# A change to a kernel

A Trainium2 kernel in Tile. Each change is traced through the code before it is run; then its result is given, and at the end why.

## The inputs

From the reference program:

~~~python
D_MODEL = 1024
BATCH = 1
SEQ = 256
DEPTH = 2
GRID_W = 64
CTX_LEN = 256
HEAD_DIM = 64
Q_BLOCK = 128
ROPE_THETA = 10000.0
NORM_EPS = 1e-6
GQA_HEADS = 8
GQA_KV_HEADS = 2
RET_HEADS = 4
RET_DK = HEAD_DIM
RET_DV = 2 * HEAD_DIM
RET_CHUNK = 128
DIFF_HEADS = D_MODEL // (2 * HEAD_DIM)
DIFF_DV = 2 * HEAD_DIM
A_Q = GQA_HEADS * HEAD_DIM
A_KV = GQA_KV_HEADS * HEAD_DIM
B_QK = RET_HEADS * RET_DK
B_V = RET_HEADS * RET_DV
EVEN_IN = A_Q + 2 * A_KV + 2 * B_QK + 2 * B_V
EVEN_MIX = A_Q + B_V
C_QK = 2 * DIFF_HEADS * HEAD_DIM
C_V = DIFF_HEADS * DIFF_DV
ODD_IN = 2 * C_QK + C_V
ODD_MIX = C_V
PEER_HEADS = 8
PEER_NKEYS = 128
PEER_EXPERTS = PEER_NKEYS * PEER_NKEYS
PEER_DKEY = 256
PEER_DHALF = PEER_DKEY // 2
PEER_TOPK = 16
PEER_BLOCK = 128
N_EVEN = (DEPTH + 1) // 2
N_ODD = DEPTH // 2
kernel_name = "hybrid_gqa_retention_diffattn_peer_dit"
_drawn_inputs = setup_inputs
def setup_inputs(seed: int = 0) -> dict:
    key = jax.random.key(seed)
    ks = jax.random.split(key, 24)
    f32 = jnp.float32
    def nrm(k, shape, scale):
        return jax.random.normal(k, shape, f32) * scale
    ret_base = jnp.log(-jnp.log1p(-jnp.exp2(-5.0 - jnp.arange(RET_HEADS, dtype=f32))))
    return {
        "x": nrm(ks[0], (BATCH, SEQ, D_MODEL), 1.0),
        "c": nrm(ks[1], (BATCH, D_MODEL), 1.0),
        "ctx": nrm(ks[2], (BATCH, CTX_LEN, D_MODEL), 1.0),
        "c_ctx": nrm(ks[3], (D_MODEL,), 1.0),
        "ada_w": nrm(ks[4], (DEPTH, D_MODEL, 6 * D_MODEL), 0.5 * D_MODEL ** -0.5),
        "ada_b": nrm(ks[5], (DEPTH, 6 * D_MODEL), 0.01),
        "norm1_g": 1.0 + nrm(ks[6], (DEPTH, D_MODEL), 0.02),
        "norm2_g": 1.0 + nrm(ks[7], (DEPTH, D_MODEL), 0.02),
        "ev_w_in": nrm(ks[8], (N_EVEN, D_MODEL, EVEN_IN), D_MODEL ** -0.5),
        "ev_w_out": nrm(ks[9], (N_EVEN, EVEN_MIX, D_MODEL), EVEN_MIX ** -0.5),
        "gqa_q_norm_g": 1.0 + nrm(ks[10], (N_EVEN, HEAD_DIM), 0.02),
        "gqa_k_norm_g": 1.0 + nrm(ks[11], (N_EVEN, HEAD_DIM), 0.02),
        "ret_log_rate": ret_base[None, None, :] + nrm(ks[12], (N_EVEN, 2, RET_HEADS), 0.05),
        "od_w_in": nrm(ks[13], (N_ODD, D_MODEL, ODD_IN), D_MODEL ** -0.5),
        "od_w_out": nrm(ks[14], (N_ODD, ODD_MIX, D_MODEL), ODD_MIX ** -0.5),
        "diff_lambda": nrm(ks[15], (N_ODD, 4, HEAD_DIM), 0.1),
        "diff_subln_g": 1.0 + nrm(ks[16], (N_ODD, DIFF_DV), 0.02),
        "peer_w_q": nrm(ks[17], (DEPTH, D_MODEL, PEER_HEADS * PEER_DKEY), D_MODEL ** -0.5),
        "peer_keys": nrm(ks[18], (DEPTH, PEER_HEADS, 2, PEER_NKEYS, PEER_DHALF), PEER_DHALF ** -0.5),
        "peer_u": nrm(ks[19], (DEPTH, PEER_EXPERTS, D_MODEL), D_MODEL ** -0.5),
        "peer_v": nrm(ks[20], (DEPTH, PEER_EXPERTS, D_MODEL), 0.5),
        "final_g": 1.0 + nrm(ks[21], (D_MODEL,), 0.02),
    }
def setup_inputs(seed=0):
    import zlib
    import numpy as np
    out = dict(_drawn_inputs(seed))
    spreads = {}
    factors = {'norm1_g': 4.419,
     'norm2_g': 3.103,
     'gqa_q_norm_g': 8.0,
     'gqa_k_norm_g': 8.0,
     'diff_subln_g': 8.0,
     'final_g': 2.751}
    for name, (base, spread) in spreads.items():
        noise = np.random.default_rng([zlib.crc32(name.encode()), seed]).standard_normal(out[name].shape)
        drawn = base * np.exp(spread * noise) if base else spread * noise
        out[name] = __import__('jax').numpy.asarray(drawn.astype(out[name].dtype))
    for name, factor in factors.items():
        out[name] = (out[name] * factor).astype(out[name].dtype)
    return out
~~~

## The kernel

This version passes the check below. Parts that the changes do not touch are left out, as marked.

~~~python
import math
from contextlib import ExitStack, contextmanager
import concourse.bass as bass
import concourse.tile as tile
from concourse import mybir
from concourse._compat import with_exitstack
F32 = mybir.dt.float32
F32R = mybir.dt.float32r
BF16 = mybir.dt.bfloat16
I32 = mybir.dt.int32
U32 = mybir.dt.uint32
AF = mybir.ActivationFunctionType
OP = mybir.AluOpType
AX = mybir.AxisListType
PSUM = bass.MemoryType.PSUM
D = 1024
T = 256
KD = 8
EPS = 1e-6
NEXP = 16384
LAM_INIT = 0.8 - 0.6 * math.exp(-0.3)
KB, VB, GB = 896, 128, 640
# ... lines 23 to 28 stand in the diff
NSTAGE, NHOT, NWS = 2, (5, 8), (2, 8)
GRATE, GTAIL = 2.2, 1.3
ACTQ, POOLQ = (0,), (1, 2, 3)
@with_exitstack
def backbone(ctx: ExitStack, tc: tile.TileContext, x, cx, ccT, ada_w, ada_b, n1g, n2g, ev_in, ev_out,
             gq, gk, rlr, od_in, od_out, dlam, dsub, w_q, keysT, u_tab, v_tab, u_t, fin_g,
             ident_h, rope_c, rope_s, rel_h, iota128_h, idec_h, out):
    nc = tc.nc
    const = ctx.enter_context(tc.tile_pool(name="const", bufs=1))
    dram = ctx.enter_context(tc.tile_pool(name="dram", bufs=2, space=bass.MemoryType.DRAM))
    P, last = {}, {}
    @contextmanager
    def pools(**sizes):
        with ExitStack() as st:
            for name, bufs in sizes.items():
                P[name] = st.enter_context(tc.tile_pool(name=name, bufs=bufs))
            yield
    @contextmanager
    def banks(mm_bufs, tr_bufs):
        with tc.tile_pool(name="ps", bufs=mm_bufs, space=PSUM) as P["ps"], tc.tile_pool(name="pt", bufs=tr_bufs, space=PSUM) as P["pt"]:
            yield
    def t4(shape, name, dt=F32):
        return P["b4"].tile(shape, dt, tag="t4", name=name)
    def t2(shape, name, dt=F32):
        return P["b2"].tile(shape, dt, tag="t2", name=name)
    def sm(shape, tag, bufs=None):
        return P["small"].tile(shape, F32, tag=tag, name=tag, bufs=bufs)
    def wk(shape, tag, dt=F32, bufs=None):
        return P["work"].tile(shape, dt, tag=tag, name=tag, bufs=bufs)
    def mm(shape, name):
        return P["ps"].tile(shape, F32, tag="mm", name=name)
    def tr(shape, name):
        return P["pt"].tile(shape, F32, tag="tr", name=name)
# ... lines 62 to 67 left out
    silu_c = load("silu_c", [128, KD, 32], ccT)
    nc.scalar.activation(silu_c, silu_c, AF.Silu)
    X = [None] * 4
    xs = ctx.enter_context(ExitStack())
    xd = dram.tile([4, 128, D], F32, name="xd", bufs=1)
    def place_X(n, src=None):
        xp = xs.enter_context(tc.tile_pool(name="xp", bufs=1, side="right"))
        for tk in range(n):
            X[tk] = xp.tile([128, D], F32, tag=f"X{tk}", name=f"X{tk}")
            if src is not None:
                nc.sync.dma_start(X[tk], src[tk])
    def spill_X(n):
        for tk in range(n):
# ... lines 81 to 87 left out
    for s, src in ((1, cx), (0, x)):
        for i in range(2):
            nc.scalar.dma_start(X[2 * s + i], src[i * 128:(i + 1) * 128, :])
# ... lines 91 to 95 left out
    def late(w):
        def get(name, shape, src):
            C[name] = load(name, shape, src, nc.sync)
        with tc.issue_after(w.ins):
            C["rel"] = t2([128, 4, 128], "rel")
            nc.sync.dma_start(C["rel"], rel_h)
            C["idec"] = t2([128, 2, 128], "idec")
# ... lines 103 to 116 left out
    def split(hi, lo, src, eng=None):
        nc.scalar.copy(hi, src)
        (eng or nc.vector).tensor_tensor(lo, src, hi.bitcast(F32), op=OP.subtract)
        return hi, lo
    def wload(src, kn, nn):
        w = P["wp"].tile([128, kn, nn], F32, tag="w", name="w", bufs=NW)
        last["w"] = nc.sync.dma_start(w, src.rearrange("(k p) n -> p k n", p=128))
        return w
    def wsplit(src, kn, nn, eng=None):
        w = wload(src, kn, nn)
        return split(P["wp"].tile([128, kn, nn], F32R, tag="wh", name="wh"), P["wp"].tile([128, kn, nn], F32R, tag="wl", name="wl"), w, eng)
# ... lines 128 to 133 left out
    def in_order():
        traced = nc.cur_bb.bb.instructions
        n = len(traced)
        yield
        for i in traced[n:]:
            if i.engine in tail:
                tc.add_manual_dep(i, tail[i.engine].name, mybir.DependencyInfo(mybir.DependencyClass.NoSync, mybir.DependencyReason.DATA),
# ... lines 141 to 154 stand in the diff
            w = wload(ada_w[l, k * 128:(k + 1) * 128, g * D:(g + 1) * D], 1, D)
            for c in range(4):
                nc.tensor.matmul(p[32 * c:32 * c + 32], silu_c[:, k, :], w[:, 0, c * 256:(c + 1) * 256], start=k == 0, stop=k == KD - 1,
                                 tile_position=(0, 32 * c))
            yield
        rows = sm([128, 256], "mrow", 2)
# ... lines 161 to 164 left out
        t = d[g] = const.tile([128, KD, 2], F32, tag=f"mod{l}{g}", name=f"mod{l}{g}")
        for j in range(2):
            nc.vector.tensor_add(t[:, j:KD:2, :], q[:, j, :, 0:2], bcol[:, l, g, j:KD:2, None].to_broadcast([128, 4, 2]))
# ... lines 168 to 170 left out
    def row_bcast(t, cols, s, psum, diag):
        for n in range(2):
            p = psum([128, 4, 128], "bc_ps")
            for k in range(4):
                dg = diag()
                nc.vector.tensor_scalar(dg, ident, cols[:, 4 * n + k, s:s + 1], None, op0=OP.mult)
                nc.tensor.matmul(p[:, k, :], ones, dg, start=True, stop=True)
            nc.scalar.copy(t[:, n * 512:(n + 1) * 512].rearrange("p (k d) -> p k d", k=4), p)
        return t
    def affine(sh, sc, ncol, l, tag):
        A = const.tile([128, 2, KD], F32, tag=tag + "A", name=tag + "A")
# ... lines 182 to 184 left out
    def norm_T(streams, aff, hi, lo, half, order={}, then=None):
        A, B = aff
        xn = {}
        for s in streams:
            ss, rs = sm([128, 2], "ss"), sm([128, 2], "rs")
            xn[s] = [t4([128, D], "xn") for _ in range(2)]
            for i in range(2):
                nc.scalar.activation(xn[s][i], X[2 * s + i], AF.Square, accum_out=ss[:, i:i + 1])
            rstd(rs, ss, D, 2)
            for i in range(2):
                nc.vector.tensor_scalar(xn[s][i], X[2 * s + i], rs[:, i:i + 1], None, op0=OP.mult)
        for k2 in range(4):
            for s in streams:
                c = slice(s * T, (s + 1) * T)
                h = half([128, 2, T], "h32")
                p = tr([128, 2, T], "h_ps")
                for a in range(2):
                    k = 2 * k2 + a
                    for n, i in enumerate(order.get(s, (0, 1))):
                        nc.tensor.transpose(p[:, a, n * 128:(n + 1) * 128], xn[s][i][:, k * 128:(k + 1) * 128], ident)
                k = 2 * k2
                nc.scalar.activation(h[:, 0, :], p[:, 0, :], AF.Identity, scale=A[:, s, k:k + 1], bias=B[:, k, s:s + 1])
                nc.vector.tensor_scalar(h[:, 1, :], p[:, 1, :], A[:, s, k + 1:k + 2], B[:, k + 1, s:s + 1], op0=OP.mult, op1=OP.add)
                split(hi[:, k:k + 2, c], lo[:, k:k + 2, c], h)
                if then:
                    then(s, k2, h)
    def project(hi, lo, w, n0, n1, step, tiles, evac, fill=iter(()), nfill=2):
        for c0 in range(n0, n1, step):
            Z = [mm([128, step], "z_ps") for _ in tiles]
            for kk in range(4):
                whi, wlo = wsplit(w[kk * 256:(kk + 1) * 256, c0:c0 + step], 2, step)
                for p, (tk, t0) in zip(Z, tiles):
                    for k in range(2):
                        lh, ll = hi[:, 2 * kk + k, t0:t0 + 128], lo[:, 2 * kk + k, t0:t0 + 128]
                        nc.tensor.matmul(p, lh, whi[:, k, :], start=kk + k == 0, stop=False)
                        nc.tensor.matmul(p, lh, wlo[:, k, :], start=False, stop=False)
                        nc.tensor.matmul(p, ll, whi[:, k, :], start=False, stop=2 * kk + k == KD - 1)
                for _ in range(nfill):
                    next(fill, None)
            for p, (tk, t0) in zip(Z, tiles):
                evac(tk, c0 - n0, p)
    def to_tiles(dst, n):
# ... lines 227 to 238 stand in the diff
        for n0 in range(0, n, 640):
            nn = min(640, n - n0)
            nh = nn // 64
            t = t4([128, nn], "ropet")
            src = zz[:, n0:n0 + nn]
# ... lines 244 to 246 left out
            for b in range(2):
                for e in range(2):
                    nc.vector.tensor_mul(t5[:, :, b, e, :], s5[:, :, b, 1 - e, :],
                                         S[:, None, b, e, :].to_broadcast([128, nh, 16]))
            z3 = src.rearrange("p (h d) -> p h d", d=64)
            nc.vector.tensor_mul(z3, z3, C["ropeC"][:, i:i + 1, :].to_broadcast([128, nh, 64]))
# ... lines 253 to 262 stand in the diff
        def squares():
            v["ss"], v["rs"] = sm([128, 4], "ss4"), sm([128, 4], "rs4")
            for hs, o in srcs:
                for a, h in enumerate(range(4)[hs]):
                    nc.scalar.activation(r[:, h, :], o[:, a, :], AF.Square, accum_out=v["ss"][:, h:h + 1])
        def root():
            rstd(v["rs"], v["ss"], 128, 4)
        def scale():
            for hs, o in srcs:
                n = len(range(4)[hs])
                nc.vector.tensor_mul(r[:, hs, :], o, v["rs"][:, hs, None].to_broadcast([128, n, 128]))
        return squares, root, scale
    kdec = const.tile([128, 2, 4], F32, name="kdec")
    gam = const.tile([128, 2, 2], F32, name="gam")
    def decay_tables(DT, decF):
        rel, idec, lg = C["rel"], C["idec"], C["lg"]
        nc.scalar.activation(lg, lg, AF.Exp)
# ... lines 280 to 283 left out
        e = t2([128, 2, 128], "dec_e")
        for h in range(4):
            for d in range(2):
                nc.scalar.activation(e[:, d, :], rel[:, d, :], AF.Exp, scale=lg[:, d, h:h + 1])
# ... lines 288 to 290 left out
        for d in range(2):
            for p in range(2):
                nc.scalar.activation(decF[:, d, p, :], idec[:, d, :], AF.Exp, scale=lp[:, d, p:p + 1])
# ... lines 294 to 296 left out
        for d in range(2):
            nc.scalar.activation(kdec[:, d, :], lg[:, d, :], AF.Exp, scale=col[:, 1 - d:2 - d])
        nc.vector.tensor_scalar(kdec, kdec, 0.125, None, op0=OP.mult)
        nc.scalar.activation(gam, lp, AF.Exp, scale=128.0)
    def even_mixer(mod, fill):
        hi, lo = (P["hT"].tile([128, KD, 512], F32R, tag=n, name=n) for n in ("hi", "lo"))
        aff1 = affine(mod[0], mod[1], n1c, 0, "a1")
        norm_T((1, 0), aff1, hi, lo, t2)
        DT, decF = wk([128, 4, 128], "DT"), wk([128, 2, 2, 128], "decF")
# ... lines 306 to 312 stand in the diff
            sq = t4([128, 640], "sq")
            nc.scalar.activation(sq, zz[:, 0:640], AF.Square)
            nc.vector.tensor_reduce(ss, sq.rearrange("p (h d) -> p h d", d=64), axis=AX.X, op=OP.add)
            rstd(rs, ss, 64, 10)
            z3 = zz[:, 0:640].rearrange("p (h d) -> p h d", d=64)
            nc.vector.tensor_mul(z3, z3, rs[:, :, None].to_broadcast([128, 10, 64]))
            nc.vector.tensor_mul(z3[:, 0:8], z3[:, 0:8], C["gq"][:, None, :].to_broadcast([128, 8, 64]))
            nc.vector.tensor_mul(z3[:, 8:10], z3[:, 8:10], C["gk"][:, None, :].to_broadcast([128, 2, 64]))
            if tk < 2:
                rope(zz, tk, 1152)
            col = lambda j: zz[:, j * 128:(j + 1) * 128]
            zT[tk] = P["z"].tile([128, 8, 128], F32, tag="zT", name="zT", bufs=4)
# ... lines 325 to 341 stand in the diff
            t = wk([128, 2, 128], "st", bufs=4)
            nc.vector.tensor_mul(t, prev, gam[:, d, :, None].to_broadcast([128, 2, 128]))
            nc.vector.tensor_add(t, t, kv[tk][:, d])
            return t
        def softmax_units(tk):
            first = 2 if tk >= 2 else 0
            nt = 4 - first
            ts = slice(tk * 128, (tk + 1) * 128)
            o = []
            def unit(heads):
                nh = len(heads)
                v = {}
                def scores():
                    v["s"] = mm([128, nh, nt * 128], "s_ps")
                    for n, (j, g) in enumerate(heads):
                        b = slice(g * 64, g * 64 + 64)
                        nc.tensor.matmul(v["s"][:, n, :], zT[tk][b, j, :], kaT[b, first * 128:], start=True, stop=True)
                def exps():
                    v["p"] = t2([128, nh, nt * 128], "prob")
                    v["sum"] = softmax_exp(v["p"], v["s"], nh)
                def scale():
# ... lines 363 to 365 left out
                def turn():
                    v["t"] = transposed([v["p"][:, n, c * 128:(c + 1) * 128] for n in range(nh) for c in range(nt)])
                def keep():
                    v["pT"] = t2([128, nh, nt, 128], "pT")
                    nc.scalar.copy(v["pT"].rearrange("p n c q -> p (n c) q"), v["t"])
                def values():
                    if not o:
                        o.append(mm([128, 4, 128], "o_ps"))
                    for n, (j, g) in enumerate(heads):
                        for c in range(nt):
                            nc.tensor.matmul(o[0][g * 64:g * 64 + 64, j, :], zv[first + c][:, g * 64:g * 64 + 64], v["pT"][:, n, c, :],
# ... lines 377 to 383 stand in the diff
        def retention_unit(tk, states):
            v = {}
            ts = slice(tk * 128, (tk + 1) * 128)
            def scores():
                v["qd"] = []
# ... lines 389 to 395 stand in the diff
                    for e in range(2):
                        b = slice(e * 64, e * 64 + 64)
                        nc.tensor.matmul(v["s"][e][:, a, :], zT[tk][b, 6 + a, :], zT[tk][b, 4 + a, :], start=True, stop=True)
            def decay():
                v["c"] = t2([128, 4, 128], "sc")
                for e in range(2):
                    nc.vector.tensor_mul(v["c"][:, 2 * e:2 * e + 2], v["s"][e], DT[:, 2 * e:2 * e + 2])
            def values():
                v["o"] = [mm([128, 2, 128], "ro_ps") for _ in range(2)]
                for e in range(2):
                    b = slice(e * 64, e * 64 + 64)
                    for a in range(2):
                        v0 = VB + (2 * a + e) * 128
                        nc.tensor.matmul(v["o"][e][:, a, :], v["c"][:, 2 * e + a, :], zv[tk][:, v0:v0 + 128], start=True, stop=False)
                        for n, (q, st) in enumerate(v["qd"]):
                            nc.tensor.matmul(v["o"][e][:, a, :], q[b, a, :], st[b, a, :], start=False, stop=n == len(v["qd"]) - 1)
            def squares():
                v["r"] = t2([128, 4, 128], "ret")
                v["n"] = head_norm(v["r"], [(slice(e, 4, 2), v["o"][e]) for e in range(2)])
# ... lines 415 to 446 stand in the diff
        lam2 = sm([128, 2], "lam2", 1)
        for a in range(2):
            nc.vector.scalar_tensor_tensor(lam4[:, 2 * a, :], lam4[:, 2 * a, :], 1.0, lam4[:, 2 * a + 1, :], op0=OP.mult,
                                           op1=OP.mult, accum_out=lam2[:, a:a + 1])
        nc.scalar.activation(lam2, lam2, AF.Exp)
# ... lines 452 to 454 left out
        hi, lo = (P["hT"].tile([128, KD, 512], F32R, tag=n, name=n) for n in ("hi", "lo"))
        aff1 = affine(mod[0], mod[1], n1c, 1, "b1")
        tiles = [(tk, tk * 128) for tk in (0, 1, 2, 3)]
        kT = P["z"].tile([128, KD, 512], F32, tag="kT", name="kT", bufs=1)
        qT = P["z"].tile([128, KD, T], F32, tag="qT", name="qT", bufs=1)
        qq, kk = ({tk: P["z"].tile([128, D], F32, tag="kq", name=n, bufs=4) for tk, _ in tl} for n, tl in (("qq", tiles[:2]), ("kk", tiles)))
        vv = {tk: P["z"].tile([128, D], F32, tag="vv", name="vv", bufs=4) for tk, _ in tiles}
        def heads_T(dst, tk, src):
            if tk < 2:
                rope(src, tk, D)
# ... lines 465 to 493 stand in the diff
                def combine():
                    p, rc = v["p"], v["sum"]
                    nc.vector.reciprocal(rc, rc)
                    nc.vector.tensor_mul(rc[:, 1:2], rc[:, 1:2], nlam)
                    nc.vector.tensor_scalar(p[:, 0, :], p[:, 0, :], rc[:, 0:1], None, op0=OP.mult)
                    nc.vector.scalar_tensor_tensor(p[:, 0, :], p[:, 1, :], rc[:, 1:2], p[:, 0, :], op0=OP.mult, op1=OP.add)
                def turn():
                    v["t"] = transposed([v["p"][:, 0, c * 128:(c + 1) * 128] for c in range(4)])
                def keep():
                    v["pT"] = t2([128, 4, 128], "pT1")
# ... lines 504 to 510 stand in the diff
                    v["r"] = t2([128, 4, 128], "ret1")
                    v["n"] = head_norm(v["r"], [(slice(0, 4), o[0])])
                    v["n"][0]()
                def gain():
                    v["n"][2]()
                    nc.vector.tensor_mul(v["r"], v["r"], C["subg"][:, None, :].to_broadcast([128, 4, 128]))
                def turn_out():
                    v["t"] = transposed([v["r"][:, n, :] for n in range(4)])
                def finish():
                    split(cat[0][:, j0:j0 + 4, ts], cat[1][:, j0:j0 + 4, ts], v["t"])
# ... lines 521 to 530 stand in the diff
        nc.vector.match_replace(out=src, in_to_replace=vals[:, 0:8], in_values=src, imm_value=NEG)
        nc.vector.max(vals[:, 8:16], src)
        nc.vector.max_index(idx[:, 8:16], vals[:, 8:16], src)
    def route_heads(r, m, ix, ixb, i12, gate):
        hs = slice(4 * r, 4 * r + 4)
        nc.vector.tensor_copy(ixb[:, :, hs], ix[:, :, hs])
        cand = wk([128, 2, 4, 112], "cand")
        for i in range(2):
            nc.vector.tensor_tensor(cand[:, i, :, 0:64].rearrange("p h (a b) -> p h a b", a=4),
                                    m[:, i, hs, 0, 0:4, None].to_broadcast([128, 4, 4, 16]),
                                    m[:, i, hs, 1, None, :].to_broadcast([128, 4, 4, 16]), op=OP.add)
            nc.vector.tensor_tensor(cand[:, i, :, 64:112].rearrange("p h (a b) -> p h a b", a=12),
                                    m[:, i, hs, 0, 4:16, None].to_broadcast([128, 4, 12, 4]),
                                    m[:, i, hs, 1, None, 0:4].to_broadcast([128, 4, 12, 4]), op=OP.add)
# ... lines 545 to 561 left out
        nc.vector.tensor_mul(rk, rk, far[:, None, :].to_broadcast([128, 2, 128]))
        nc.vector.tensor_add(rk, rk, abf[:, :, 0, :])
        for a in range(2):
            oh = wk([128, 128, 16], "oh", BF16)
            nc.vector.tensor_tensor(oh, rk[:, a, :, None].to_broadcast([128, 128, 16]),
                                    C["iota16"][:, None, :].to_broadcast([128, 128, 16]), op=OP.is_equal)
            for i in range(2):
                o4 = oh[:, i * 64:(i + 1) * 64].rearrange("p (h k) n -> p h k n", h=4)
                nc.vector.tensor_mul(o4, o4, ixb[:, i, hs, a, None, :].to_broadcast([128, 4, 16, 16]))
# ... lines 571 to 576 left out
        nc.vector.tensor_sub(g, b3, b3[:, :, 0:1].to_broadcast([128, 8, 16]))
        nc.scalar.activation(g, g, AF.Exp)
        gs = sm([128, 8], "gs")
        nc.vector.tensor_reduce(gs, g, axis=AX.X, op=OP.add)
# ... lines 581 to 583 left out
    def peer_route(l, hi, lo, streams, order, done):
# ... lines 585 to 588 left out
                    wk([128, 2, 2, 128], f"i12{s}"), P["gate"].tile([128, 2, 128], F32, tag=f"gate{s}", name=f"gate{s}"))
        for n in range(8):
# ... lines 591 to 595 left out
                w = P["wp"].tile([128, 2, 256], F32, tag="w", name="w", bufs=NWQ)
                nc.sync.dma_start(w, w_q[l, n, :, 2 * kk:2 * kk + 2, :])
                whi, wlo = split(*(P["wp"].tile([128, 2, 256], F32R, tag=t, name=t, bufs=NWS[l]) for t in ("wh", "wl")), w, eng)
# ... lines 599 to 605 left out
            qT = t4([128, 2, n_t], "qT")
# ... lines 607 to 651 left out
    def dense_experts(l, slots, hi, lo, tiles, g2, upools, rows=None):
        nt = len(slots)
        ntok, ntc = nt * 128, nt * 8
        R, up, ub, ab, vb, ab_stack = upools
        ur, us, ps, act, vr, vs, ws = ({} for _ in range(7))
# ... lines 657 to 663 left out
        def mm_u(e):
            if e < 128:
                uh, ul = us.pop(e)
                p = ps[e] = up.tile([128, ntok], F32, tag="u", name="u_ps")
                for k in range(KD):
                    nc.tensor.matmul(p, uh[:, k, :], hi[:, k, 0:ntok], start=k == 0, stop=False)
                    nc.tensor.matmul(p, uh[:, k, :], lo[:, k, 0:ntok], start=False, stop=False)
                    nc.tensor.matmul(p, ul[:, k, :], hi[:, k, 0:ntok], start=False, stop=k == KD - 1)
        def gelu(e):
            if e < 128:
                act[e] = ab.tile([128, ntok], F32, tag="act", name="act", bufs=R + 1)
                nc.scalar.activation(act[e], ps.pop(e), AF.Gelu)
        with ExitStack() as st:
            wb = st.enter_context(tc.tile_pool(name="wb", bufs=2))
            def load_v(e):
                if e < 128:
                    vr[e] = vb.tile([128, D], F32, tag="t4", name="vr")
                    nc.sync.dma_start(vr[e], v_tab[l * NEXP + e * 128:l * NEXP + (e + 1) * 128, :])
            def split_v(e):
                if e < 128:
                    vs[e] = split(*(vb.tile([128, D], F32R, tag="t4", name=n) for n in ("vh", "vl")), vr.pop(e))
            gd = dram.tile([ntc, 128, 128, 16], F32, tag=f"gd{l}", name=f"gd{l}", bufs=1)
            with tc.tile_pool(name="stage", bufs=1) as sp, tc.tile_pool(name="gps", bufs=4, space=PSUM) as gps:
                stage = {}
                def group(j, c, q):
                    t, v = c * 16 + q * 4, {}
                    i1, i2, gt = (slots[j][:, n, t:t + 4, None].to_broadcast([128, 4, 128]) for n in range(3))
                    one = [slots[j][:, :, t + a:t + a + 1] for a in range(4)]
                    iota = C["iota128"][:, None, :].to_broadcast([128, 4, 128])
                    def find():
                        v["o"] = o1, o2 = [sp.tile([128, 4, 128], F32, tag=n, name=n, bufs=NHOT[l]) for n in ("o1", "o2")]
                        if q in ACTQ:
                            for a in range(4):
                                nc.scalar.activation(o2[:, a, :], C["iota128"], AF.Abs, scale=-1.0, bias=one[a][:, 1])
                        else:
                            nc.vector.tensor_tensor(o2, iota, i2, op=OP.is_equal)
                        if q in POOLQ:
                            nc.vector.tensor_tensor(o1, iota, i1, op=OP.is_equal)
                        else:
                            for a in range(4):
                                nc.vector.tensor_scalar(o1[:, a, :], C["iota128"], one[a][:, 0], one[a][:, 2], op0=OP.is_equal, op1=OP.mult)
                    def weigh():
                        o1, o2 = v["o"]
                        if q in ACTQ:
                            nc.scalar.activation(o2, o2, AF.Relu, scale=-1.0, bias=1.0)
                        if q in POOLQ:
                            nc.gpsimd.tensor_tensor(o1, o1, gt, op=OP.mult)
                    def join():
                        o1, o2 = v["o"]
                        v["p"] = gps.tile([128, 4, 128], F32, tag="g", name="g_ps")
                        for a in range(4):
                            nc.tensor.matmul(v["p"][:, a, :], o2[:, a, :], o1[:, a, :], start=True, stop=True)
                    def keep():
                        if q == 0:
                            stage[c] = sp.tile([128, 128, 16], F32, tag="stage", name="stage", bufs=NSTAGE)
                        nc.scalar.copy(stage[c][:, :, q * 4:q * 4 + 4], v["p"].rearrange("p t i -> p i t"))
# ... lines 720 to 726 stand in the diff
                    mm_u(e)
                    gelu(e)
            ring = st.enter_context(tc.tile_pool(name="ring", bufs=2))
            yp = st.enter_context(tc.tile_pool(name="yp", bufs=1, space=PSUM))
            y = [yp.tile([128, 2, 512], F32, tag=f"y{j}", name=f"y{j}") for j in range(nt)]
# ... lines 732 to 743 left out
            def mm_v(e):
                (wh, wl), (vh, vl) = ws.pop(e), vs.pop(e)
                for j in range(nt):
# ... lines 747 to 752 left out
            if rows:
                rp = st.enter_context(tc.tile_pool(name="rp", bufs=1))
                f = rp.tile([128, D], F32, tag="f", name="f")
                side = gather_uv(f, *rows[1:], rp, [min(256, int(GRATE * (e + 1)), 256 - int(GTAIL * (127 - e))) for e in range(128)])
                ys.append((rows[0], f))
# ... lines 758 to 766 left out
            for e in range(128):
                with in_order():
# ... lines 769 to 779 left out
                    if e == 122:
                        gb = ring.tile([128, 2, D], F32, tag="G", name="gb")
                        for s in sorted({tk // 2 for tk in tiles}):
                            row_bcast(gb[:, s], g2, s, lambda sh, n: up.tile(sh, F32, tag="u", name=n),
                                      lambda: wb.tile([128, 128], F32, tag="diag", name="diag"))
            for _ in side:
                pass
            ab_stack.close()
            place_X(4 if l == 0 else 2, xd)
            ys = [(tk, y[j].rearrange("p a n -> p (a n)")) for j, tk in enumerate(tiles)] + ys
            for tk, yy in ys:
                t = vb.tile([128, D], F32, tag="t4", name="gt")
                nc.vector.tensor_mul(t, gb[:, tk // 2], yy)
                nc.vector.tensor_add(X[tk], X[tk], t)
    mod, mod1 = {}, {}
    ORDER = {0: (0, 1), 1: (3, 2)}
    with pools(z=1, work=1, b4=4, b2=B20, hT=1, wp=2, small=4), banks(6, 2):
        for _ in mods((mod, 0, 0), (mod, 0, 1)):
            pass
        even_mixer(mod, mods(*[(mod, 0, g) for g in (2, 3, 4, 5)], (mod1, 1, 0), (mod1, 1, 1)))
    @contextmanager
    def expert_pools(l, n_t, ntok, ahead):
        with pools(hx=1, b4=6, small=4, gate=1, ub=2), tc.tile_pool(name="up", bufs=2, space=PSUM) as up:
            hi, lo = [P["hx"].tile([128, KD, n_t], F32R, tag=n, name=n) for n in ("hi2", "lo2")]
            def route_pools():
                spill_X(n_t // 128)
                ab = ab_stack.enter_context(tc.tile_pool(name="ab", bufs=1, side="right"))
                return (ahead, up, P["ub"], ab, P["b4"], ab_stack)
            ab_stack = ExitStack()
            yield hi, lo, route_pools
    with expert_pools(0, 512, 384, AHEAD0) as (hi, lo, route_pools):
        gp = P["gate"]
        sl = [gp.tile([128, 3, 128], F32, tag=f"sl{j}", name=f"sl{j}") for j in range(3)]
        eid = gp.tile([128, 128], I32, tag="eid", name="eid")
        h2 = gp.tile([128, D], F32, tag="h2", name="h2")
        with banks(4, 2):
            aff2 = affine(mod[3], mod[4], n2c, 0, "a2")
# ... lines 817 to 820 left out
            norm_T((1, 0), aff2, hi, lo, t4, {1: (1, 0)}, turn_back)
            def done(s, r, i12, gate):
# ... lines 823 to 826 left out
                    nc.vector.tensor_copy(eid[:, c], eidf)
            upools = route_pools()
            with pools(wp=2, work=1):
                R = peer_route(0, hi, lo, (0, 1), ORDER, done)
                for j, tk in enumerate((0, 1, 3)):
# ... lines 832 to 838 stand in the diff
        with banks(4, 2):
            norm_T((0,), affine(mod1[3], mod1[4], n2c, 1, "b2"), hi, lo, t4)
            upools = route_pools()
            with pools(wp=2, work=1):
                i12, gate = peer_route(1, hi, lo, (0,), ORDER, lambda *a: None)[0]
                for i in range(2):
                    slots_T(sl[i], [i12[:, 0, i, :], i12[:, 1, i, :], gate[:, i, :]])
        dense_experts(1, sl, hi, lo, (0, 1), mod1[5], upools)
    fin = P["small"] = ctx.enter_context(tc.tile_pool(name="fin", bufs=2))
    fg = fin.tile([128, D], F32, tag="fg", name="fg", bufs=1)
    nc.scalar.dma_start(fg, bcast(fin_g, D))
    for i in range(2):
        ss, rs = sm([128, 1], "ssf"), sm([128, 1], "rsf")
        t = fin.tile([128, D], F32, tag="fin", name="fin")
        nc.scalar.activation(t, X[i], AF.Square, accum_out=ss)
        rstd(rs, ss, D, 1)
        nc.vector.scalar_tensor_tensor(t, X[i], rs, fg, op0=OP.mult, op1=OP.mult)
# ... lines 856 to 872 left out
def kernel(**inputs):
# ... lines 874 to 877 left out
    I = {k: np.asarray(v) for k, v in inputs.items()}
    cst = _constants()
    perm = [h * 64 + d for j in range(4) for h in (j, j + 4) for d in range(64)]
    cols = perm + list(range(512, 640)) + list(range(768, 1280)) + list(range(640, 768)) + list(range(1280, 2304))
    rows = perm + list(range(512, 1024))
    arrays = [
        ("x", I["x"].reshape(256, 1024)),
        ("cx", I["ctx"].reshape(256, 1024)),
        ("ccT", np.stack([I["c"].reshape(8, 128).T, I["c_ctx"].reshape(8, 128).T] * 16, 2)),
# ... lines 887 to 914 left out
    for name, a in arrays:
        a = np.ascontiguousarray(a)
        feed[f"in_{name}_dram"] = a
        args.append(nc.dram_tensor(f"in_{name}_dram", a.shape, mybir.dt.from_np(a.dtype), kind="ExternalInput").ap())
    args.append(nc.dram_tensor("out_0_dram", (256, 1024), F32, kind="ExternalOutput").ap())
# ... lines 920 to 923 left out
~~~

## The check

Each version is built for the chip and then run in the instruction-level simulator with its race detector on. The run must end, and the outputs must be finite and agree with the reference within bounds. A version can fail by a data race, a semaphore race, a deadlock, NaN or inf, wrong values, a read of memory that it has not written, or a refusal by the build. The simulator fills memory that was never written with NaN and refuses most reads of bytes that still belong to an earlier tile. Tile gives a tile its slot at its first write; tiles of one tag take their slots in the order in which the code first writes them, while other ready work may be reordered; a deadlock over slots is found when the kernel is built.

## Change 1, to the kernel above

~~~diff
--- before.py
+++ after.py
@@ -23,6 +23,7 @@
 NEG = -3.0e38
 NROW = 6
 NW = 6
+RET = (1, 6, 11, 16)
 B20, B21 = 12, 8
 NRAW, NWQ, LATE = 3, 4, 8
 AHEAD0, AHEAD1 = 27, 24
@@ -141,14 +142,18 @@
                                   reason="in_order")
             tail[i.engine] = i
     tail = {}
-    def pipeline(units):
+    def pipeline(units, between={}):
         tail.clear()
         n = max(len(u) for u in units)
         for i in range(len(units) + n):
+            if i in between:
+                between[i]()
             with in_order():
-                for k in [*range(n - 1, 3, -1), 1, 2, 3, 0]:
-                    if 0 <= i - k < len(units) and k < len(units[i - k]) and units[i - k][k]:
-                        units[i - k][k]()
+                for kind, order in ((list, [5, 4, 1, 2, 3, 0, *range(n - 1, 5, -1)]), (tuple, range(n - 1, -1, -1))):
+                    for k in order:
+                        u = units[i - k] if 0 <= i - k < len(units) else ()
+                        if type(u) is kind and k < len(u) and u[k]:
+                            u[k]()
     def mod_group(d, l, g):
         p = mm([128, 256], "mod_ps")
         for k in range(KD):
@@ -227,12 +232,13 @@
         def evac(tk, c0, p):
             (nc.vector.tensor_copy if tk % 2 else nc.scalar.copy)(dst[tk][:, c0:c0 + n], p)
         return evac
-    def out_project(cat, w, g1, tiles):
-        g = {tk // 2: row_bcast(t4([128, D], "gbc"), g1, tk // 2, mm, lambda: sm([128, 128], "diag", 2)) for tk, _ in tiles[::2]}
+    def gain_rows(g1, s):
+        return row_bcast(t4([128, D], "gbc"), g1, s, mm, lambda: sm([128, 128], "diag", 2))
+    def out_project(cat, w, g, tiles):
         def evac(tk, c0, p):
             t = t2([128, 512], "res")
             c = slice(c0, c0 + 512)
-            nc.vector.tensor_mul(t, p, g[tk // 2][:, c])
+            nc.vector.tensor_mul(t, p, g[:, c])
             nc.vector.tensor_add(X[tk][:, c], X[tk][:, c], t)
         project(cat[0], cat[1], w, 0, D, 512, tiles, evac)
     def rope(zz, i, n):
@@ -253,10 +259,14 @@
             nc.vector.tensor_add(src, src, t)
     def softmax_exp(p, s_ps, n):
         mx, sums = sm([128, n], "mx", 8), sm([128, n], "sums", 8)
-        nc.vector.tensor_reduce(mx, s_ps, axis=AX.X, op=OP.max)
+        if isinstance(s_ps, list):
+            for a in range(n):
+                nc.vector.tensor_reduce(mx[:, a:a + 1], s_ps[a], axis=AX.X, op=OP.max)
+        else:
+            nc.vector.tensor_reduce(mx, s_ps, axis=AX.X, op=OP.max)
         nc.vector.tensor_scalar(mx, mx, -0.125, None, op0=OP.mult)
         for a in range(n):
-            nc.scalar.activation(p[:, a, :], s_ps[:, a, :], AF.Exp, bias=mx[:, a:a + 1], scale=0.125, accum_out=sums[:, a:a + 1])
+            nc.scalar.activation(p[:, a, :], s_ps[a] if isinstance(s_ps, list) else s_ps[:, a, :], AF.Exp, bias=mx[:, a:a + 1], scale=0.125, accum_out=sums[:, a:a + 1])
         return sums
     def head_norm(r, srcs):
         v = {}
@@ -306,7 +316,7 @@
         tiles = [(tk, tk * 128) for tk in (2, 3, 0, 1)]
         zr, zv = ({tk: P["z"].tile([128, 1152], F32, tag=n, name=n, bufs=4) for tk, _ in tiles} for n in ("zr", "zv"))
         kaT = wk([128, 512], "kaT")
-        zT, kv = {}, {}
+        zT, kd, kv, cat = {}, {}, {}, []
         def prep(tk):
             zz = zr[tk]
             ss, rs = sm([128, 10], "ss10"), sm([128, 10], "rs10")
@@ -325,17 +335,16 @@
             nc.vector.tensor_copy(kaT[:, tk * 128:(tk + 1) * 128], transposed([col(4)])[:, 0, :])
             nc.scalar.copy(zT[tk][:, 0:4], transposed([col(j) for j in range(4)]))
             nc.vector.tensor_copy(zT[tk][:, 4:8], transposed([col(j) for j in range(5, 9)]))
+            kd[tk] = t2([128, 2, 4, 64], "kd")
+            for d in range(2):
+                nc.gpsimd.tensor_mul(kd[tk][:, d], zz[:, KB:KB + 256].rearrange("p (h d) -> p h d", d=64),
+                                     kdec[:, d, :, None].to_broadcast([128, 4, 64]))
         def kv_state(tk):
-            zz = zr[tk]
-            kd = t2([128, 2, 4, 64], "kd")
-            for d in range(2):
-                nc.vector.tensor_mul(kd[:, d], zz[:, KB:KB + 256].rearrange("p (h d) -> p h d", d=64),
-                                     kdec[:, d, :, None].to_broadcast([128, 4, 64]))
             p = mm([128, 2, 2, 128], "kv_ps")
             for d in range(2):
                 for h in range(4):
                     a = (h % 2) * 64
-                    nc.tensor.matmul(p[a:a + 64, d, h // 2, :], kd[:, d, h, :], zv[tk][:, VB + h * 128:VB + h * 128 + 128], start=True, stop=True)
+                    nc.tensor.matmul(p[a:a + 64, d, h // 2, :], kd[tk][:, d, h, :], zv[tk][:, VB + h * 128:VB + h * 128 + 128], start=True, stop=True)
             kv[tk] = t2([128, 2, 2, 128], "kv")
             nc.scalar.copy(kv[tk], p)
         def state(d, prev, tk):
@@ -377,7 +386,7 @@
                                              start=c == 0, stop=c == nt - 1)
                 def finish():
                     split(cat[0][:, 0:4, ts], cat[1][:, 0:4, ts], o[0])
-                return [scores, exps, scale, turn, keep, values, finish if heads[-1] == (3, 1) else None, None]
+                return [scores, exps, scale, turn, keep, values, finish if heads[-1] == (3, 1) else None]
             if first:
                 return [unit([(j, g), (j + 1, g)]) for j in (0, 2) for g in range(2)]
             return [unit([(j, g)]) for j in range(4) for g in range(2)]
@@ -389,7 +398,7 @@
                 for d in range(2):
                     if states[d] is not None:
                         q = wk([128, 2, 128], "qd", bufs=4)
-                        nc.vector.tensor_mul(q, zT[tk][:, 4:6], decF[:, d])
+                        nc.gpsimd.tensor_mul(q, zT[tk][:, 4:6], decF[:, d])
                         v["qd"].append((q, states[d]))
                 v["s"] = [mm([128, 2, 128], "sc_ps") for _ in range(2)]
                 for a in range(2):
@@ -415,32 +424,37 @@
                 v["n"][0]()
             def gate():
                 v["n"][2]()
-                nc.vector.tensor_mul(v["r"], v["r"], zv[tk][:, GB:GB + 512].rearrange("p (h d) -> p h d", h=4))
+                nc.gpsimd.tensor_mul(v["r"], v["r"], zv[tk][:, GB:GB + 512].rearrange("p (h d) -> p h d", h=4))
             def turn():
                 v["t"] = transposed([v["r"][:, h, :] for h in range(4)])
             def finish():
                 split(cat[0][:, 4:8, ts], cat[1][:, 4:8, ts], v["t"])
-            return [scores, decay, values, squares, lambda: v["n"][1](), gate, turn, finish]
+            return scores, decay, values, squares, lambda: v["n"][1](), gate, turn, finish
         project(hi, lo, ev_in, 0, 1152, 384, tiles, to_tiles(zr, 384), fill)
         late(last["w"])
         decay_tables(DT, decF)
         for tk in (2, 3, 0, 1):
             prep(tk)
-        project(hi, lo, ev_in, 1152, 2304, 384, tiles, to_tiles(zv, 384), fill)
-        for _ in fill:
-            pass
+        project(hi, lo, ev_in, 1152, 1920, 384, tiles, to_tiles(zv, 384), fill)
         for tk in (2, 3, 0, 1):
             kv_state(tk)
-            nc.scalar.activation(zv[tk][:, GB:GB + 512], zv[tk][:, GB:GB + 512], AF.Silu)
-        cat = [P["hT"].tile([128, KD, 512], F32R, tag=n, name="cat" + n) for n in ("hi", "lo")]
         f1, b1 = kv[2][:, 0], kv[3][:, 1]
         f2, b2 = state(0, f1, 3), state(1, b1, 2)
+        g = [gain_rows(mod[2], n) for n in range(2)]
+        def gates():
+            project(hi, lo, ev_in, 1920, 2304, 384, tiles, to_tiles({tk: zv[tk][:, 768:] for tk in range(4)}, 384), fill)
+            for _ in fill:
+                pass
+            for tk in (2, 3, 0, 1):
+                nc.scalar.activation(zv[tk][:, GB:GB + 512], zv[tk][:, GB:GB + 512], AF.Silu)
+            cat.extend(P["hT"].tile([128, KD, 512], F32R, tag=n, name="cat" + n) for n in ("hi", "lo"))
         units = [u for tk in (2, 3, 0, 1) for u in softmax_units(tk)]
-        for n, tk, states in ((0, 2, (None, b1)), (5, 3, (f1, None)), (10, 0, (f2, state(1, b2, 1))), (15, 1, (state(0, f2, 0), b2))):
+        for n, tk, states in ((RET[0], 2, (None, b1)), (RET[1], 3, (f1, None)), (RET[2], 0, (f2, state(1, b2, 1))),
+                              (RET[3], 1, (state(0, f2, 0), b2))):
             units.insert(n, retention_unit(tk, states))
-        pipeline(units)
-        out_project(cat, ev_out, mod[2], tiles[:2])
-        out_project(cat, ev_out, mod[2], tiles[2:])
+        pipeline(units, {5: gates})
+        out_project(cat, ev_out, g[1], tiles[:2])
+        out_project(cat, ev_out, g[0], tiles[2:])
     def odd_mixer(mod, fill):
         lam4 = sm([128, 4, 64], "lam4", 1)
         nc.scalar.dma_start(lam4, bcast(dlam, 256))
@@ -465,29 +479,32 @@
             for j0 in (0, 4):
                 (nc.vector.tensor_copy if j0 else nc.scalar.copy)(
                     dst[:, j0:j0 + 4, tk * 128:(tk + 1) * 128], transposed([src[:, (j0 + j) * 128:(j0 + j + 1) * 128] for j in range(4)]))
-        with banks(6, 2):
-            for s in range(2):
-                norm_T((s,), aff1, hi, lo, t2)
-            project(hi, lo, od_in, 0, 1024, 512, tiles[:2], to_tiles(qq, 512))
-            for tk in (0, 1):
-                heads_T(qT, tk, qq[tk])
-            project(hi, lo, od_in, 1024, 2048, 512, tiles, to_tiles(kk, 512), fill)
-            for tk in range(4):
-                heads_T(kT, tk, kk[tk])
-            project(hi, lo, od_in, 2048, 3072, 512, tiles, to_tiles(vv, 512), fill)
-            for _ in fill:
-                pass
-        cat = [P["hT"].tile([128, KD, T], F32R, tag=n, name="cat" + n) for n in ("hi", "lo")]
+        for s in range(2):
+            norm_T((s,), aff1, hi, lo, t2)
+        project(hi, lo, od_in, 0, 1024, 512, tiles[:2], to_tiles(qq, 512), fill, 1)
+        for tk in (0, 1):
+            heads_T(qT, tk, qq[tk])
+        project(hi, lo, od_in, 1024, 2048, 512, tiles, to_tiles(kk, 512), fill, 3)
+        for _ in fill:
+            pass
+        for tk in range(4):
+            heads_T(kT, tk, kk[tk])
+        cat, g = [], gain_rows(mod[2], 0)
+        def values_of(n):
+            project(hi, lo, od_in, 2048 + n * 512, 2560 + n * 512, 512, tiles, to_tiles({tk: vv[tk][:, n * 512:] for tk in vv}, 512))
+        def last_values():
+            values_of(1)
+            cat.extend(P["hT"].tile([128, KD, T], F32R, tag=n, name="cat" + n) for n in ("hi", "lo"))
         def diff_units(i, j0):
             o = []
             ts = slice(i * 128, (i + 1) * 128)
             def unit(j):
                 h, v = j0 + j, {}
                 def scores():
-                    v["s"] = P["ps"].tile([128, 2, 512], F32, tag="ds", name="ds_ps", bufs=2)
+                    v["s"] = [mm([128, 512], "ds_ps") for _ in range(2)]
                     for a in range(2):
                         b = slice(a * 64, a * 64 + 64)
-                        nc.tensor.matmul(v["s"][:, a, :], qT[b, h, i * 128:(i + 1) * 128], kT[b, h, :], start=True, stop=True)
+                        nc.tensor.matmul(v["s"][a], qT[b, h, i * 128:(i + 1) * 128], kT[b, h, :], start=True, stop=True)
                 def exps():
                     v["p"] = t4([128, 2, 512], "prob1")
                     v["sum"] = softmax_exp(v["p"], v["s"], 2)
@@ -504,7 +521,7 @@
                     nc.scalar.copy(v["pT"], v["t"])
                 def values():
                     if not o:
-                        o.append(P["ps"].tile([128, 4, 128], F32, tag="do", name="do_ps", bufs=2))
+                        o.append(mm([128, 4, 128], "do_ps"))
                     for c in range(4):
                         nc.tensor.matmul(o[0][:, j, :], v["pT"][:, c, :], vv[c][:, h * 128:(h + 1) * 128], start=c == 0, stop=c == 3)
                 def squares():
@@ -521,10 +538,8 @@
                 last = [squares, lambda: v["n"][1](), gain, turn_out, finish] if j == 3 else [None] * 5
                 return [scores, exps, combine, turn, keep, values] + last
             return [unit(j) for j in range(4)]
-        with banks(2, 2):
-            pipeline([u for i in range(2) for j0 in (0, 4) for u in diff_units(i, j0)])
-        with banks(6, 2):
-            out_project(cat, od_out, mod[2], tiles[:2])
+        pipeline([u for i in range(2) for j0 in (0, 4) for u in diff_units(i, j0)], {5: lambda: values_of(0), 9: last_values})
+        out_project(cat, od_out, g, tiles[:2])
     def top16(vals, idx, src):
         nc.vector.max(vals[:, 0:8], src)
         nc.vector.max_index(idx[:, 0:8], vals[:, 0:8], src)
@@ -720,7 +735,7 @@
                         if q == 3:
                             nc.sync.dma_start(gd[j * 8 + c], stage[c])
                     return [find, weigh, None, join, keep]
-                pipeline([group(j, c, q) for j in range(nt) for c in range(8) for q in range(4)])
+                pipeline([tuple(group(j, c, q)) for j in range(nt) for c in range(8) for q in range(4)])
                 for e in range(R):
                     load_u(e)
                     split_u(e, nc.vector if l and e >= R - LATE and e % 2 else nc.gpsimd)
@@ -832,7 +847,7 @@
                     i12, gate = R[tk // 2]
                     slots_T(sl[j], [i12[:, 0, tk % 2, :], i12[:, 1, tk % 2, :], gate[:, tk % 2, :]])
         dense_experts(0, sl, hi, lo, (0, 1, 3), mod[5], upools, (2, eid, R[1][1][:, 0, :], h2))
-    with pools(z=1, small=4, wp=2, b2=B21, b4=5, hT=1):
+    with pools(z=1, small=4, wp=2, b2=B21, b4=5, hT=1), banks(6, 2):
         odd_mixer(mod1, mods(*[(mod1, 1, g) for g in (2, 3, 4, 5)]))
     with expert_pools(1, T, T, AHEAD1) as (hi, lo, route_pools):
         sl = [P["gate"].tile([128, 3, 128], F32, tag=f"sl{j}", name=f"sl{j}") for j in range(2)]
~~~

### Trace

1. Hunks in order.
 - `RET` constant: insertion indices.
 - `pipeline`: a `between` dict called outside `in_order`; list units run first, then tuple units.
 - `gain_rows`/`out_project`: gain rows (tag t4, PSUM tag mm) made earlier.
 - `softmax_exp`: accepts a list of score tiles.
 - `prep`/`kv_state`: `kd` (t2, four tiles) moves to `prep`, on GpSimd.
 - Softmax unit loses a trailing None; `qd` and gate multiplies move to GpSimd; the retention unit becomes a tuple.
 - Even mixer: last 384 columns of `ev_in` projected in `gates` at trip 5; `fill` drained there.
 - Odd mixer: one `banks(6, 2)`, all score, value and Z tiles on mm; V projections at trips 5 and 9.
 - Experts: groups become tuples.

2. GpSimd operands. `kd[tk]`, `zz`, `kdec`, `zT`, `decF`, `v["r"]` and `zv` all come from SBUF pools. The Trainium skill's PSUM page bars GpSimd from PSUM only, and the PSUM read in `gate` stays in `v["n"][2]()` on the Vector engine. Legal.

3. Are the late zv columns written before use? Columns 0:768 come from the project 1152–1920. Retention values read `VB`..640, softmax values read 0:128. `gates` writes `zv[tk][:, 768:]` and then applies Silu to 640:1152. The first reader is `gate` of unit 1, at trip 6, after trip 5. `cat` is filled in `gates`; its first `finish` is later. Closed by `pipeline(units, {5: gates})`.

4. Tag t2 has 12 slots: four `kd`, four `kv`, plus `rel`, `idec` and `dec_e`, which die in `decay_tables` before `prep`. `kd` dies in `kv_state`. Room remains.

5. The state of `fill` when the pipeline starts. It has six groups, and each `mod_group` yields once per k, eight times: 48 yields. The first project makes 3·4·2 = 24 `next` calls, the shortened second one 2·4·2 = 16. After 40 calls, group 5 has issued k = 7 but not its copy to `rows`, so its `mod_ps` (p5) holds one mm slot through trips 0–4. The body of `mods` is left out; 48 matches the old six column steps of eight calls exactly.

6. mm slots (six) at entry to `gates`, trip 5. Units: 0 softmax, 1 retention tk 2, 2–4 softmax, 5 softmax tk 3, 6 retention.
 - Unit 1 runs scores at 1, decay at 2, values at 3 (two `ro_ps`), squares at 4, root at 5, gate at 6. `scale`, called in gate, reads `o`. So both `ro_ps` are live across `gates`.
 - Unit 4 wrote `s_ps` at trip 4; its `exps` is traced at 5, after `gates`.
 - Then Z takes four tiles: two + one (s) + one (p5) + four = 8 against 6.

7. Can p5 and the s tile be freed ahead of Z? The copy of p5 depends only on finished matmuls. `exps` of unit 4 sits in the `in_order` chain after earlier Vector and Scalar work, none of it needing a new mm slot; before it in trip 5 stands only `values` of unit 0, which is TensorE work. Both can be scheduled while Z waits. That leaves ro0, ro1, Z0–Z3: exactly six, so Z itself fits.

8. Can the two `ro_ps` be freed as well? Gate runs in trip 6 after the list units. There `exps` of unit 5 comes first, and its Vector `tensor_reduce` reads the `s_ps` that unit 5 wrote in trip 5, after `gates`. `in_order` chains gate's Vector multiply behind that reduce. That `s_ps` is a later mm tile than Z and than anything `fill` makes in `gates`, and a tag's tiles get their first writes in code order. So ro0 and ro1 stay held until all mm tiles of `gates` have had slots.

9. The next mm tile in `gates`. Call 41 finishes group 5 and opens group 6: p6 = `mm([128, 256], "mod_ps")`. The six slots are ro0, ro1, Z0–Z3, so p6 must await a Z release. A Z is released only after `kk` 3, the matmul with `stop=2 * kk + k == KD - 1`, and its evacuation. Can the Z matmuls overtake p6's? No mm slot stops them, and `gates` is outside `in_order`; the question moves to their weights.

10. Tag "w" has `bufs=NW`, six slots, shared by `wsplit` and `mod_group`. Code order in `gates` with nfill = 2: z0, m0, m1, z1, m2, m3, z2, m4, m5, z3, m6, m7.
 - z0, m0, m1, z1, m2, m3 take six.
 - m0–m3 are read only by p6 matmuls, which are blocked.
 - z0's split frees its slot: z2 enters. z1's split frees one: m4 enters. z2's split (its `wh`/`wl` follow the `kk` 0 matmuls) frees one: m5 enters.
 - Now m0–m5 hold all six. z3 must wait for one of them.

11. The cycle: z3's load waits for m0's slot; m0 waits for p6's first matmul; p6 waits for a Z or `ro_ps` slot; Z waits for z3's weights; `ro_ps` waits for gate, behind unit 5's scores, behind p6 in tag order. Nothing outside breaks it. In the old code the same interleave left 4 Z + 1 mod = 5 slots with nothing else live, so p6 always had a slot.

12. Odd mixer, trips 5 and 9. Its `fill` gets 2·4·1 + 2·4·3 = 32 calls for four groups and is drained before the pipeline. At trip 5, two score tiles (freed by a ready `exps`) and four Z make six. At trip 9 one `do_ps`, held until gain at 11, plus four Z make five, and the two score tiles of unit 8 go with their `exps`. No extra weights come from `fill`. No stall.

13. Expert groups as tuples run k from 4 down to 0: keep, join, weigh, find. Each stage takes what an earlier trip wrote, with `NHOT` 5 or 8 covering the span. Sound.

14. Weighing: operands, widths and reads hold. The slot cycle at `gates` follows from tag order and the `in_order` chain on every schedule, with the hidden body of `mods` and the scheduler's freedom as the doubt. The forecast is a deadlock over slots, found at the build.

Verdict before the run: it deadlocks (chance of passing: 20 in 100).

### Result

The version deadlocked.

~~~text
DeadlockException: Deadlock detected!
Tile mod_ps_1692 (needed by I-1695, InstMatmult from kernel.py::162) is waiting for a slot of tag 'mm' of pool 'ps' (bufs=6); all of that tag's slots are held by ro_ps_1618, ro_ps_1619, z_ps_1650, z_ps_1651, z_ps_1652, z_ps_1653.
Tile w_1789 (needed by I-1790, InstDMACopy from kernel.py::124) is waiting for a slot of tag 'w' (without tag= or offset=, a tile's tag is its name) of pool 'wp' (bufs=6); all of that tag's slots are held by w_1693, w_1699, w_1735, w_1741, w_1777, w_1783.
If the tiles on a line above must be live at the same time, raise bufs= for their tag or give some of them another tag.
[cut]
~~~

## Trying a fix

Steps 9 to 11 found it: `mod_ps_1692` is p6, shut out by two `ro_ps` and four `z_ps`; `w_1789` is z3, shut out by six `w` tiles, m0 to m5. The message is cut. Draining `fill` before the pipeline removes p6 and its weights from `gates`.

~~~diff
--- before.py
+++ after.py
@@ -437,4 +437,6 @@
             prep(tk)
         project(hi, lo, ev_in, 1152, 1920, 384, tiles, to_tiles(zv, 384), fill)
+        for _ in fill:
+            pass
         for tk in (2, 3, 0, 1):
             kv_state(tk)
@@ -443,7 +445,5 @@
         g = [gain_rows(mod[2], n) for n in range(2)]
         def gates():
-            project(hi, lo, ev_in, 1920, 2304, 384, tiles, to_tiles({tk: zv[tk][:, 768:] for tk in range(4)}, 384), fill)
-            for _ in fill:
-                pass
+            project(hi, lo, ev_in, 1920, 2304, 384, tiles, to_tiles({tk: zv[tk][:, 768:] for tk in range(4)}, 384))
             for tk in (2, 3, 0, 1):
                 nc.scalar.activation(zv[tk][:, GB:GB + 512], zv[tk][:, GB:GB + 512], AF.Silu)
~~~

With `fill` drained early, `gates` opens only four Z tiles. Beside two `ro_ps` they make exactly six, once the ready `exps` of unit 4 frees its score tile. Only Z's own loads then use tag "w" there. Later `o_ps` tiles overlap `ro_ps` and scores at up to six, each with a ready release. The odd mixer already drains first and counts six at trip 9. The zero margin and hidden lines remain the risk. Chance of passing: 85 in 100.

The patched version passed the check.

The run confirms that the slot cycle is gone and the build ends; it was not run on a chip. The patch cures the fault and keeps the late projection in `gates`, but gives up the filler's overlap with it. The forecast's "counts six at trip 9" is false: step 12 counts six at trip 5 and five at trip 9. Starting retention later through `RET` is another place.

## Why change 1 failed

The rule is that a tile's slot comes free only after its last reader, and tiles of one tag are first written in code order. A held tile whose last reader is chained behind a later tile of the same tag therefore cannot make room for any tile between the two. Before the change, the projections and `for _ in fill:` all stood ahead of `pipeline(units)`, so no `ro_ps` was live while the projection and its filler drew on tag `mm`.

On a chip. The build stops while the instructions are being ordered, so no program exists and nothing reaches a chip.

The trace in hindsight. Steps 5 to 11 decided it, and they hold. The tile numbers bear out step 10: the six holders of tag `w` come in three pairs, as m0 to m5 do, and the tile that waits follows them, where z3 stands.

Step 5 leaned on the left-out body of `mods`. The recount holds: 24 + 16 = 40 calls of 48. The blocked `mod_ps` lies after the four Z tiles, and no older `mod_ps` or scores tile is among the holders, which agrees with step 7. The first result settles the doubt in step 14 about the scheduler's freedom. The odd mixer, closed in step 12, stands unchanged in the patched version, which passed, so no second fault lay behind the first.

To carry over. When a projection is moved into a running pipeline, add up per tag the tiles still live across that point, its own tiles and those its filler opens, and check whether the last reader of each held tile is chained behind work that needs a later slot of the same tag, directly or through a slot of another tag, as the Z tiles were through tag `w`.
